# A change to a kernel

A Trainium2 kernel in raw Bass. Each change is traced through the code before it is run; then its result is given, and at the end why.

## The inputs

From the reference program:

~~~python
D_MODEL = 1024
BATCH = 1
SEQ = 512
DEPTH = 2
N_MIXERS = 2
N_MLA = (DEPTH + 1) // 2
N_HGRN = DEPTH // 2
MLA_HEADS = 8
MLA_Q_LORA = 512
MLA_KV_LORA = 256
MLA_NOPE = 128
MLA_ROPE = 64
MLA_V = 128
ROPE_BASE = 10000.0
ATTN_BLOCK = 128
HGRN_HEADS = 8
HGRN_DK = D_MODEL // HGRN_HEADS
HGRN_DV = D_MODEL // HGRN_HEADS
HGRN_CHUNK = 32
D_FF = 4 * D_MODEL
EPS = 1e-6
CHUNK = 64
Q_BLOCK = 128
A_HEADS = 8
A_LAT = 128
IDX_HEADS = 8
IDX_DIM = 64
TOPK_MAX = 256
A_Q_COLS = A_HEADS * A_LAT
A_IN_COLS = A_Q_COLS + A_LAT + IDX_HEADS * IDX_DIM + IDX_DIM + IDX_HEADS
B_HEADS = D_MODEL // 256
B_DK = D_MODEL // B_HEADS
B_DV = 2 * B_DK
B_IN_COLS = 2 * D_MODEL + 2 * (B_HEADS * B_DV)
D_FF_2 = 2816
CONV_W = 3
N_A = (DEPTH + N_MIXERS - 1) // N_MIXERS
N_B = DEPTH // N_MIXERS
_drawn_inputs = setup_inputs
def setup_inputs(seed=0):
    out = dict(first_inputs(seed))
    for name, value in second_inputs(seed + 1).items():
        if name != "x":
            out[name + "_2"] = value
    return out
def setup_inputs(seed=0):
    import zlib
    import numpy as np
    out = dict(_drawn_inputs(seed))
    spreads = {}
    factors = {'hgrn_lb_logits': 7.977,
     'norm_mix_g_2': 3.666,
     'norm_ffn_g_2': 5.184,
     'a_q_g_2': 8.0,
     'a_k_g_2': 8.0,
     'a_iq_g_2': 8.0,
     'a_ik_g_2': 8.0,
     'b_out_g_2': 8.0,
     'f_conv_b_2': 8.0}
    for name, (base, spread) in spreads.items():
        noise = np.random.default_rng([zlib.crc32(name.encode()), seed]).standard_normal(out[name].shape)
        drawn = base * np.exp(spread * noise) if base else spread * noise
        out[name] = __import__('jax').numpy.asarray(drawn.astype(out[name].dtype))
    for name, factor in factors.items():
        out[name] = (out[name] * factor).astype(out[name].dtype)
    return out
~~~

## The kernel

This version passes the check below. Parts that the changes do not touch are left out, as marked.

~~~python
from contextlib import ExitStack
import numpy as np
import concourse.bass as bass
from concourse import mybir
F32 = mybir.dt.float32
F32R = mybir.dt.float32r
I32 = mybir.dt.int32
ALU = mybir.AluOpType
ACT = mybir.ActivationFunctionType
P = 128
T = 512
TB = T // P
D = 1024
DC = D // P
# ... lines 15 to 25 left out
DSA_HEADS, DSA_LAT, IDX_HEADS, IDX_DIM = 8, 128, 8, 64
# ... lines 27 to 67 left out
    def __init__(self, sem, per=1, credit=0):
        self.sem, self.per, self.credit = sem, per, credit
    def at(self, j, i=0):
        return self.sem, i * self.per + (j + 1 + self.credit)
class Slab:
    def __init__(self, kc, units, parts):
        self.kc, self.units, self.parts = kc, units, parts
        self.loads = len(parts(0))
# ... lines 76 to 80 left out
        self.base = before.end if before else 0
# ... lines 82 to 86 left out
        self.first, at = [], 0
# ... lines 88 to 111 left out
        last = min(self.before_last, self.slabs[-1].units) if self.turns > 1 else self.before_last
# ... lines 113 to 126 left out
def program(nc, x, positions, norm_gains, mla_w_in, mla_q_norm, mla_kv_norm, mla_w_uq, mla_w_ukv, mla_w_o, hgrn_w_in,
# ... lines 128 to 130 left out
    with ExitStack() as ctx:
        def sb(name, width, dt=F32, parts=P):
# ... lines 133 to 135 left out
        def signal(name, per=1, credit=0):
            return Signal(sem(name), per, credit)
# ... lines 138 to 144 left out
        def tile(t, c, width=T):
            return t[:, bass.ds(c * width, width)]
# ... lines 147 to 150 left out
        a_hi, a_lo = sb("a_hi", DC * T, F32R), sb("a_lo", DC * T, F32R)
        g_hi, g_lo = sb("g_hi", DC * T, F32R), sb("g_lo", DC * T, F32R)
        acc = sb("acc", DC * T)
        F = sb("F", 20 * T)
# ... lines 155 to 158 left out
        ident, ones, ones_half = tab["ident"], tab["ones"], tab["ones_half"]
        inv_freq, rope_sign, eps = (tab["small"][:, k:k + 1] for k in range(3))
        zero, halves = tab["small"][:, 3:4], tab["small"][:, 4:6]
# ... lines 162 to 165 left out
        wi_tok = sb("wi_tok", TB * IDX_HEADS)
        iq_log, iq_rstd = sb("iq_log", TB * IDX_HEADS), sb("iq_rstd", TB * IDX_HEADS)
        r_log, r_square, r_col = (sb(n, TB) for n in ("r_log", "r_square", "r_col"))
# ... lines 169 to 174 left out
        tmp = [tile(F, 4), tile(F, 5)]
        psum = [ctx.enter_context(nc.psum_tensor(f"proj{b}", [P, T], F32)) for b in range(RING)]
        aux = [ctx.enter_context(nc.psum_tensor(f"aux{b}", [P, T], F32)) for b in range(4)]
        def rows(ap, width=P):
# ... lines 179 to 181 left out
        at = 0
# ... lines 183 to 223 left out
        def plain(w, k0=0, kc=DC, width=256, col=lambda i: 0):
            v = kpn(w)
            k = k0 if callable(k0) else (lambda i: k0)
            return Slab(kc, width // P, lambda i: [(0, width, v[:, bass.ds(k(i), kc), bass.ds(col(i), width)])])
        stages = []
        def stage(n, slabs):
            s = Stage(stages[-1] if stages else None, n, slabs)
            stages.append(s)
            return s
# ... lines 233 to 257 left out
        def mlp_stage(l):
            return stage(FF // D, [plain(mlp_w1[l], col=lambda i, c=c: i * D + c * 256) for c in range(4)]
                         + [plain(mlp_w2[l], k0=lambda i: i * DC, col=lambda i, c=c: c * 256) for c in range(4)])
        st_mlp = [mlp_stage(0)]
        hg_w = kpn(hgrn_w_in[0])
        st_hg = stage(HG_HEADS, [Slab(DC, 2, lambda i, a=a: [(128 * r, 128, hg_w[:, :, bass.ds(i * P + (a + r) * D, P)])
                                                            for r in range(2)]) for a in (0, 2)])
        st_hg_o = square_out(hgrn_w_o[0])
        st_mlp.append(mlp_stage(1))
        dsa_w = kpn(a_w_in_2[0])
        o1 = DSA_HEADS * DSA_LAT
# ... lines 269 to 277 stand in the diff
            up = kpn(f_w_up_2[l])
            def blocks(n, first, size):
                pairs = [Slab(DC, 2, lambda i, j=j: [(0, P, up[:, :, bass.ds(i * D + (first + j) * P, P)]),
                                                     (P, P, up[:, :, bass.ds(i * D + FF2 + (first + j) * P, P)])])
                         for j in range(size)]
                return stage(n, pairs + [plain(f_w_down_2[l], k0=lambda i: i * DC + first, kc=size,
                                               col=lambda i, c=c: c * 256) for c in range(4)])
# ... lines 285 to 288 left out
        def ret_slabs(part, h):
# ... lines 290 to 292 left out
            if part == "out":
                return [plain(b_w_out_2[0], k0=lambda i: h(i) * (RET_DV // P), kc=RET_DV // P, width=512,
                              col=lambda i, c=c: 512 * c) for c in range(2)]
# ... lines 296 to 316 left out
        sq_ready, sq_used = signal("sq_ready"), signal("sq_used")
        log_ready, rstd_ready = signal("log_ready"), signal("rstd_ready")
# ... lines 319 to 321 left out
        def log_and_exp(act):
            act.preload_act_table_set("natural_log_exp_and_others")
        class Norm:
            squares = groups_done = 0
            def __init__(self, chunks, turns=1, groups=1, matrix=ones, size=None, bank=aux[0]):
                self.chunks, self.per, self.gper = chunks, chunks * groups, groups
                self.matrix, self.bank, self.size = matrix, bank, size or chunks * P
                self.base, self.gbase = Norm.squares, Norm.groups_done
                Norm.squares += turns * self.per
                Norm.groups_done += turns * groups
            def square(self, act, src, c, g=0, i=0):
                m, n = self.base + g * self.chunks + c, len(sq)
                before = m - n + 1 if c >= n else m - c
                if before > 0:
                    act.wait_ge(sq_used.sem, i * self.per + before)
                act.activation(sq[c % n], src, ACT.Square).then_inc(sq_ready.sem, 1)
            def sum(self, pe, c, g=0, i=0):
                m = self.base + g * self.chunks + c
                if c == 0 and self.gbase + g > 0:
                    pe.wait_ge(log_ready.sem, i * self.gper + self.gbase + g)
                pe.wait_ge(sq_ready.sem, i * self.per + m + 1)
                pe.matmul(self.bank[:], self.matrix[:], sq[c % len(sq)], start=c == 0,
                          stop=c == self.chunks - 1).then_inc(sq_used.sem, 1)
            def sum_tokens(self, pe, c, column, groups):
                m, n = self.base + c, groups.shape[1]
                if c == 0:
                    pe.wait_ge(log_ready.sem, self.gbase)
                pe.wait_ge(sq_ready.sem, m + 1)
                for b in range(TB):
                    k = column(b)
                    last = pe.matmul(self.bank[:, k:k + n], sq[c % 2][:, b * P:b * P + P], groups, start=True, stop=True)
                last.then_inc(sq_used.sem, 1)
            def root(self, act, g=0, i=0, users=None, to=rstd):
                n = self.gbase + g
                if n > 0:
                    act.wait_ge(rstd_ready.sem, i * self.gper + n)
                act.wait_ge(sq_used.sem, i * self.per + self.base + (g + 1) * self.chunks)
                act.activation(log_ms, self.bank[:], ACT.Ln, bias=eps, scale=1.0 / self.size).then_inc(log_ready.sem, 1)
                act.wait_ge(log_ready.sem, i * self.gper + n + 1)
                if users is not None:
                    act.wait_ge(*users)
                act.activation(to, log_ms, ACT.Exp, scale=-0.5).then_inc(rstd_ready.sem, 1)
            def ready(self, g=0, i=0):
                return rstd_ready.sem, i * self.gper + self.gbase + g + 1
        class AddedNorm(Norm):
# ... lines 367 to 369 left out
            def square(self, act, src, c):
                n = len(self.tiles)
                if c == 0 and self.tiles is sq and self.load:
                    log_and_exp(act)
                if self.base > 0 and c == 0:
                    act.wait_ge(sq_used.sem, self.base)
                if c > n:
                    act.wait_ge(sq_used.sem, self.base + c - n)
                act.activation(self.tiles[c % n] if c else self.running, src, ACT.Square).then_inc(sq_ready.sem, 1)
                if c == self.chunks - 1 and self.tiles is not sq and self.load:
                    log_and_exp(act)
            def add(self, dve, c):
# ... lines 382 to 386 left out
            def sum(self, pe):
                if self.gbase > 0:
                    pe.wait_ge(log_ready.sem, self.gbase)
                pe.wait_ge(sq_used.sem, self.base + self.chunks - 1)
                pe.matmul(self.bank[:], ones[:], self.total, start=True, stop=True).then_inc(sq_used.sem, 1)
        class LastDirect(AddedNorm):
            def add(self, dve, c):
# ... lines 394 to 398 left out
            def sum(self, pe):
                if self.gbase > 0:
                    pe.wait_ge(log_ready.sem, self.gbase)
                pe.wait_ge(sq_used.sem, self.base + self.chunks - 2)
                pe.matmul(self.bank[:], ones[:], self.total, start=True, stop=False).then_inc(sq_used.sem, 1)
                pe.wait_ge(sq_ready.sem, self.base + self.chunks)
                pe.matmul(self.bank[:], ones[:], self.tiles[(self.chunks - 1) % len(self.tiles)], start=False,
                          stop=True).then_inc(sq_used.sem, 1)
        class PairedNorm(Norm):
# ... lines 408 to 410 left out
            def square(self, act, src, c, i):
                if c == 0:
                    act.wait_ge(sq_used.sem, i * self.per + self.base)
                if c == 3:
                    act.wait_ge(sq_used.sem, i * self.per + self.base + 1)
                act.activation(sq[c % 2] if c else self.running, src, ACT.Square).then_inc(sq_ready.sem, 1)
            def add(self, dve, c, i):
# ... lines 418 to 422 left out
            def sum(self, pe, i):
                pe.wait_ge(log_ready.sem, i * self.gper + self.gbase)
                pe.wait_ge(sq_used.sem, i * self.per + self.base + 2)
                pe.matmul(self.bank[:], ones[:], self.total, start=True, stop=False).then_inc(sq_used.sem, 1)
                pe.wait_ge(sq_ready.sem, i * self.per + self.base + 4)
                pe.matmul(self.bank[:], ones[:], sq[1], start=False, stop=True).then_inc(sq_used.sem, 1)
# ... lines 429 to 442 left out
        def open_unit(pe, st, j, i):
            pe.wait_ge(lo_split, st.done(j, i))
            if st.base + j >= RING:
                pe.wait_ge(bank_free[st.bank(j)], st.uses(j, i))
        def unit_chunk(pe, st, j, k, kc, hi, lo, k0=0):
            r = st.bank(j)
            w = slice(k * P, k * P + P)
            xh, xl = tile(hi, k0 + k), tile(lo, k0 + k)
            pe.matmul(psum[r][:], w_hi[r][:, w], xh, start=k == 0, stop=False)
            pe.matmul(psum[r][:], w_hi[r][:, w], xl, start=False, stop=False)
            last = pe.matmul(psum[r][:], w_lo[r][:, w], xh, start=False, stop=k == kc - 1)
            if k == kc - 1:
                last.then_inc(unit_done, 1)
        def unit(pe, st, j, kc, hi, lo, i=0, k0=0, ready=None):
            open_unit(pe, st, j, i)
            for k in range(kc):
                if ready:
                    pe.wait_ge(*ready(k))
                unit_chunk(pe, st, j, k, kc, hi, lo, k0)
# ... lines 462 to 487 left out
        def arrived(eng, st, j, i=0):
            eng.wait_ge(unit_done, st.done(j, i))
            return psum[st.bank(j)]
        def taken(st, j):
            return bank_free[st.bank(j)], 1
        def emptied(eng, st, j, i=0):
            eng.wait_ge(bank_free[st.bank(j)], st.uses(j, i) + 1)
# ... lines 495 to 519 left out
            def sum_in_unit(self, pe, st, j, hi, lo):
                open_unit(pe, st, j, 0)
                for k in range(DC):
                    if k == DC // 2:
                        self.norm.sum(pe)
                    unit_chunk(pe, st, j, k, DC, hi, lo)
# ... lines 526 to 536 left out
                        dve.scalar_tensor_tensor(tmp[c % 2], tile(acc, c), gain("norm", self.gain_at + c), rstd,
                                                 ALU.mult, ALU.mult).then_inc(self.scaled.sem, 1)
# ... lines 539 to 542 left out
        class Attention:
# ... lines 544 to 605 left out
            def act(self, act, i, out_hi):
                for s in range(self.n + 5):
# ... lines 608 to 612 left out
                    if s < self.n:
                        w, r = self.keys(s), slice(s % RING, s % RING + 1)
                        act.wait_ge(*self.biased.at(s, i))
                        act.activation(self.pr[s % RING][:, 0:w], self.pr[s % RING][:, 0:w], ACT.Exp,
                                       bias=(row_bias if self.row_scale else row_min)[:, r],
                                       scale=self.row_scale(s)[1] if self.row_scale else -1.0,
# ... lines 619 to 623 left out
        def causal(table, b):
            return tab[table][:, (TB - 1 - b) * P:T]
# ... lines 626 to 629 left out
        pre_mla = LateNorm("norm", 0, tile(F, 12), sq + [tmp[0]] + [tile(F, 8 + k) for k in range(4)], load=True)
# ... lines 631 to 649 left out
        class Mlp:
            def __init__(self, l):
                self.l, self.st = l, st_mlp[l]
                self.pre = LateNorm("norm", 32 * l + 16, tile(F, 8), [tile(F, 10 + k) for k in range(DC - 1)])
# ... lines 654 to 658 left out
            def pe(self, pe):
                def block(i, first):
# ... lines 661 to 666 left out
                    for m in range(DC):
                        unit(pe, self.st, DC + m, DC, g_hi, g_lo, i,
                             ready=(lambda k: self.split.low.at(k, i)) if m == 0 else None)
# ... lines 670 to 718 left out
        class OutProj:
# ... lines 720 to 728 left out
            def pe(self, pe, ready, begun=0):
                if begun:
                    pe.wait_ge(*ready(DC - 1))
# ... lines 732 to 736 left out
            def act(self, act):
                for m in range(DC):
                    bank = arrived(act, self.st, m)
                    self.post.norm.square(act, bank[:], m)
                    act.copy(tile(acc, m), bank[:]).then_inc(*taken(self.st, m))
# ... lines 742 to 749 left out
        pre_hg = LateNorm("norm", 32, tile(F, 7), [tile(F, 10 + k) for k in range(DC - 1)])
# ... lines 751 to 767 left out
        hg_u, hg_state_ready = signal("hg_u"), signal("hg_state_ready", HG_N - 1)
        hg_o, hg_y = signal("hg_o"), signal("hg_y", credit=1)
        n_hg = Norm(1, turns=HG_HEADS, bank=aux[1])
# ... lines 771 to 773 left out
        mlp.append(Mlp(1))
        pre_dsa = LateNorm("mix", 0, tile(F, 14), [tile(F, 6 + k) for k in range(DC - 1)])
        dsa_factor = tile(F, 15)
# ... lines 777 to 795 stand in the diff
        n_dq = Norm(DSA_TURN, groups=DSA_HEADS // DSA_TURN, size=DSA_LAT, bank=aux[2])
        q_ln_ready, q_rough_ready = (signal(f"q_{n}_ready", DSA_HEADS // DSA_TURN) for n in ("ln", "rough"))
        q_step = signal("q_step", 5)
        at_dsa = [Attention(DSA_TURN, 1, DSA_SCALE, [tile(F, k) for k in (10, 11, 18, 19)], sq,
                            lambda t, g=g: (q_rstds[:, g * DSA_COLS + t:g * DSA_COLS + t + 1],
                                            q_rstd_neg[:, g * DSA_COLS + t:g * DSA_COLS + t + 1]))
# ... lines 802 to 808 stand in the diff
                self.pre = LateNorm("ffn", DC * l, tile(F, 14), load=l == 1)
                self.u = [[tile(F, 6 + 2 * s + r) for r in range(2)] for s in range(2)]
                self.x = [[aux[2 * s + r][:] for r in range(2)] for s in range(2)]
                self.parts = []
                for k, (st, first, size) in enumerate(st_ffn[l]):
                    self.parts.append((st, first, size, Split(size, st.turns), shared("ffn_tap2", 2 * size, st.turns),
                                       shared("ffn_tap1", 2 * size, st.turns), shared("ffn_tap0", 2 * size, st.turns),
                                       shared("ffn_silu", size, st.turns)))
                self.last = st_ffn[l][-1]
            def h_at(self, c):
                st, _, size = self.last
# ... lines 820 to 834 left out
            def act(self, act, h_at):
                self.pre.act(act, h_at)
                l = self.l
                for st, first, size, split, tap2, tap1, tap0, silu in self.parts:
                    def block(i):
                        for j in range(size):
                            for s in range(2):
# ... lines 842 to 844 left out
                                act.activation(u, self.x[s][j % 2], ACT.Identity, bias=conv_col(l, 3, c),
                                               scale=conv_col(l, 2, c)).then_inc(tap2.sem, 1)
# ... lines 847 to 850 left out
                            act.copy(tile(g_hi, j), self.x[1][j % 2]).then_inc(split.high.sem, 1)
                    turns(act, st.turns, block)
            def dve(self, dve, then=None):
                dve.wait_ge(*self.pre.norm.ready())
# ... lines 855 to 910 left out
        def _(sp):
# ... lines 912 to 933 left out
            for b in range(TB):
                sp.wait_ge(*out_ready.at(2 * b + 1))
                sp.dma_start(out.rearrange("a t d -> (a t) d")[b * P:b * P + P, :], acc[:, b * D:b * D + D]).then_inc(stored, 16)
            sp.wait_ge(stored, 16 * TB)
# ... lines 938 to 943 stand in the diff
                        pool.wait_ge(loaded[st.slot(q)], st.loaded(q, i))
                        v = raw_view(st.slot(q), s)
                        for m in range(s.units):
                            j = st.first[q] + m
                            r = st.bank(j)
                            if st.base + j >= RING:
# ... lines 950 to 954 left out
                            nothing = zero.rearrange("p (a b) -> p a b", a=1)
# ... lines 956 to 958 left out
                                               ALU.subtract).then_inc(hi_split, 1)
                            pool.wait_ge(hi_split, st.done(j, i))
                            if n:
# ... lines 962 to 967 stand in the diff
            act.dma_start(pos_i.bitcast(I32), positions.partition_broadcast(P)).then_inc(first_in, 16)
            for k in FIRST_TABLES:
# ... lines 970 to 985 left out
            act.activation(lb[:, DC:3 * DC], lb[:, DC:3 * DC], ACT.Exp).then_inc(lb_exp.sem, 1)
# ... lines 987 to 996 left out
            def mla_heads(st, i):
                for a in range(2):
                    for j, dst in ((0, qn[2 * a]), (1, qn[2 * a + 1]), (3, kn[2 * a]), (4, vT[0]), (5, kn[2 * a + 1]), (6, vT[1])):
                        j += PAIR * a
                        bank = arrived(act, st, j)
                        act.copy(dst, bank[:]).then_inc(*taken(st, j))
                        if j in V_AFTER:
                            hh = V_AFTER[j]
                            act.wait_ge(*v_turned.at(hh, i))
                            act.copy(vtok[hh], aux[2 + hh % 2][:]).then_inc(v_ready.sem, 1)
# ... lines 1007 to 1015 left out
            def hg_gates(i):
# ... lines 1017 to 1019 left out
                act.activation(hg_logf, hg_f, ACT.Ln).then_inc(hg_logf_ready.sem, 1)
                log_and_exp(act)
                act.wait_ge(*hg_d_ready.at(0, i))
                act.activation(hg_e[0], hg_d, ACT.Exp).then_inc(hg_e_ready.sem, 1)
                act.activation(hg_e[1], hg_d, ACT.Exp, scale=-1.0).then_inc(hg_e_ready.sem, 1)
                act.activation(hg_e[2], hg_b, ACT.Exp).then_inc(hg_e_ready.sem, 1)
                act.wait_ge(*hg_d2_ready.at(0, i))
                act.activation(hg_e[3], hg_d2, ACT.Exp).then_inc(hg_e_ready.sem, 1)
            def hg_turned(i):
                act.wait_ge(*hg_v_turned.at(0, i))
                act.copy(hg_v, aux[2][:]).then_inc(hg_v_ready.sem, 1)
                act.wait_ge(*hg_k_turned.at(0, i))
                act.copy(hg_kT, aux[1][:]).then_inc(hg_kT_ready.sem, 1)
# ... lines 1033 to 1044 left out
            log_and_exp(act)
            hg_turned(HG_HEADS - 1)
            hg_normed(HG_HEADS - 1)
# ... lines 1048 to 1074 stand in the diff
                act.wait_ge(sq_used.sem, n_dq.base + (g + 1) * DSA_TURN)
                act.wait_ge(*r_factors.at(0))
                for b in range(TB):
                    last = act.activation(act_block(q_ms[:], g, b), act_block(aux[2], g, b), ACT.Identity, bias=eps,
                                          scale=r_square[:, b:b + 1])
                last.then_inc(log_ready.sem, 1)
                act.wait_ge(log_ready.sem, n_dq.gbase + g + 1)
# ... lines 1082 to 1109 stand in the diff
            ffn[0].act(act, lambda c: (bank_free[st_dsa_o.bank(c)], st_dsa_o.uses(c) + 1))
            pre_ret.act(act, ffn[0].h_at)
            def ret_head(st, i, h, last):
                for m in range(RV):
                    act.wait_ge(*ret_v_turned.at(m, h))
                    act.copy(ret_vtok.rearrange("p (b e) -> p b e", b=TB)[:, :, m * P:(m + 1) * P],
# ... lines 1116 to 1121 left out
                for m in range(RV):
                    act.wait_ge(*ret_o.at(m, h))
                    n_ret.square(act, aux[2 + m % 2][:], m, h)
                    act.copy(ret_raw[m], aux[2 + m % 2][:]).then_inc(ret_raw_ready.sem, 1)
# ... lines 1126 to 1136 left out
        def _(dve):
# ... lines 1138 to 1208 left out
            def rotate(st, j, dst, done):
                bank = arrived(dve, st, j)
                dve.tensor_tensor(tmp[0], bank[:], rope_cos, ALU.mult)
                for r in range(0, P, MLA_ROPE // 2):
                    here = slice(r, r + MLA_ROPE // 2)
                    other = r ^ (MLA_ROPE // 2)
                    last = dve.tensor_tensor(tmp[1][here, :], bank[other:other + MLA_ROPE // 2, :], rope_sin[here, :], ALU.mult)
# ... lines 1216 to 1232 left out
                at_mla.dve(dve, i, lambda t: causal("causal", t % TB), lambda hh: tile(a_lo, i * MLA_TURN + hh),
                           lambda hh: tile(a_hi, i * MLA_TURN + hh))
# ... lines 1235 to 1276 left out
            def hg_states(i):
# ... lines 1278 to 1282 left out
                for n in range(HG_N - 1):
# ... lines 1284 to 1287 left out
                    else:
                        dve.wait_ge(*hg_state_ready.at(n - 1, i))
                        last = (n + 1) * HG_CHUNK - 1
                        dve.scalar_tensor_tensor(state(n + 1), state(n), hg_dec[:, last:last + 1], u,
                                                 ALU.mult, ALU.add).then_inc(hg_state_ready.sem, 1)
            def hg_after(i):
                dve.wait_ge(*n_hg.ready(0, i))
                dve.scalar_tensor_tensor(tmp[1], aux[0][:], gain("hg_o", 0), rstd, ALU.mult, ALU.mult).then_inc(hg_y.sem, 1)
# ... lines 1296 to 1298 left out
                dve.tensor_tensor(tmp[0], tmp[1], hg_gate, ALU.mult).then_inc(s_hg.whole.sem, 1)
# ... lines 1300 to 1310 left out
            mlp[1].dve(dve, pre_dsa)
            pre_dsa.adds(dve)
            dve.wait_ge(*pre_dsa.norm.ready())
# ... lines 1314 to 1335 stand in the diff
            by_block = lambda t, g: t[:, g * DSA_COLS:(g + 1) * DSA_COLS].rearrange("p (c b) -> p c b", b=TB)
            each_head = lambda t: t.rearrange("p (c b) -> p c b", c=1).to_broadcast([P, DSA_TURN, TB])
            def q_refine(g):
# ... lines 1339 to 1344 left out
                dve.tensor_scalar(q_work[:, s], q_work[:, s], -0.5, 1.5, ALU.mult, ALU.add).then_inc(q_step.sem, 1)
# ... lines 1346 to 1350 left out
                dve.wait_ge(*q_step.at(4, g))
                dve.tensor_scalar(q_rstd_neg[:, s], q_rstds[:, s], -1.0, None, ALU.mult).then_inc(rstd_ready.sem, 1)
                dve.wait_ge(*n_dq.ready(g))
# ... lines 1354 to 1362 stand in the diff
                        q_refine(0)
                    dve.max(top8[:], score)
                    dve.drain()
                    dve.match_replace(score, top8[:], score, GONE)
                    dve.drain()
                dve.tensor_scalar(score, score, GONE / 2, NEG, ALU.is_gt, ALU.mult).then_inc(dsa_bias_ready.sem, 1)
                if b == 1:
                    dve.wait_ge(*n_key.ready())
                    dve.scalar_tensor_tensor(dsa_kT, dsa_cT, qk_gain[:], rstd, ALU.mult, ALU.mult).then_inc(key_ready.sem, 1)
# ... lines 1372 to 1377 left out
            for m in range(DC):
                bank = arrived(dve, st_dsa_o, m)
                dve.tensor_tensor(tile(hT, m), bank[:], tile(hT, m), ALU.add).then_inc(*taken(st_dsa_o, m))
# ... lines 1381 to 1384 left out
            dve.wait_ge(*pre_ret.norm.ready())
# ... lines 1386 to 1389 left out
            def ret_rotate(st, j, i, h):
                s_ret.free(dve, 0, h)
                for s, dst in ((0, ret_q), (1, ret_k)):
# ... lines 1393 to 1397 left out
                    dve.tensor_tensor(tmp[0], p1[:], ret_sin[:], ALU.mult).then_inc(ret_part.sem, 1)
                    dve.tensor_tensor(tmp[1], p0[:], ret_sin[:], ALU.mult).then_inc(*taken(st, u0))
                    dve.tensor_tensor(dst[1], p1[:], ret_cos[:], ALU.mult).then_inc(*taken(st, u1))
                    dve.wait_ge(*ret_part.at(2 * s + 1, h))
                    dve.tensor_tensor(dst[0], dst[0], tmp[0], ALU.subtract).then_inc(ret_qk_ready.sem, 1)
                    emptied(dve, st, u1, i)
                    dve.tensor_tensor(dst[1], tmp[1], dst[1], ALU.add).then_inc(ret_qk_ready.sem, 1)
# ... lines 1405 to 1467 left out
        def _(pe):
# ... lines 1469 to 1494 left out
            def mla_heads(st, i):
                for j in range(st.per):
# ... lines 1497 to 1501 left out
                    else:
                        unit(pe, st, j, MLA_KV // P, g_hi, g_lo, k0=4,
                             ready=(lambda k: s_c.low.at(4 + k)) if j == 3 else None)
# ... lines 1505 to 1513 left out
                def score(t, o, w):
# ... lines 1515 to 1594 left out
            n_hg.sum(pe, 0, 0, HG_HEADS - 2)
# ... lines 1596 to 1599 left out
            hg_output(HG_HEADS - 1)
            n_hg.sum(pe, 0, 0, HG_HEADS - 1)
            out_hg.early(pe, (3,), hg_ready)
# ... lines 1603 to 1664 stand in the diff
                if g == 0 and t == 2:
                    for q in range(DSA_HEADS - RING, DSA_HEADS):
                        emptied(pe, st_dsa, Q0 + q)
                if g == 0 and t == 3:
                    pe.wait_ge(log_ready.sem, n_dq.gbase + DSA_HEADS // DSA_TURN)
                hh, b = g * DSA_TURN + t // TB, t % TB
                return pe.matmul(o[:, 0:w], tile(acc, hh)[:, b * P:b * P + P], dsa_kT[:, 0:w], start=True, stop=True)
            for g in range(DSA_HEADS // DSA_TURN):
# ... lines 1673 to 1726 left out
            def ret_out(st, j, i, h, paired=False):
                if paired:
                    unit_pair(pe, st, j, RV, g_hi, g_lo, i, lambda k: s_ret.low.at(k, h))
                for m in range(2 if paired else 0, DC):
                    unit(pe, st, j + m, RV, g_hi, g_lo, i,
                         ready=(lambda k: s_ret.low.at(k, h)) if m == 0 else None)
# ... lines 1733 to 1770 left out
~~~

## The check

Each version is built for the chip and then run in the instruction-level simulator with its race detector on. The run must end, and the outputs must be finite and agree with the reference within bounds. A version can fail by a data race, a semaphore race, a deadlock, NaN or inf, wrong values, a read of memory that it has not written, or a refusal by the build. The simulator fills memory that was never written with NaN and refuses most reads of bytes that still belong to an earlier tile.

## Change 1, to the kernel above

~~~diff
--- before.py
+++ after.py
@@ -269,9 +269,12 @@
         o2 = o1 + DSA_LAT
         o3 = o2 + IDX_HEADS * IDX_DIM
         IDX_KW = IDX_DIM + IDX_HEADS
-        st_dsa = stage(1, [plain(a_w_in_2[0], col=lambda i, c=c: o2 + 256 * c) for c in range(2)] + [
-            Slab(DC, 2, lambda i: [(0, IDX_KW, dsa_w[:, :, o3:o3 + IDX_KW]), (IDX_KW, P - IDX_KW, dsa_w[:, :, o3:o3 + P - IDX_KW]),
-                                   (P, P, dsa_w[:, :, o1:o2])])]
+        st_dsa = stage(1, [
+            plain(a_w_in_2[0], col=lambda i: o2),
+            plain(a_w_in_2[0], width=P, col=lambda i: o2 + 2 * P),
+            Slab(DC, 1, lambda i: [(0, IDX_KW, dsa_w[:, :, o3:o3 + IDX_KW]), (IDX_KW, P - IDX_KW, dsa_w[:, :, o3:o3 + P - IDX_KW])]),
+            plain(a_w_in_2[0], width=P, col=lambda i: o2 + 3 * P),
+            plain(a_w_in_2[0], width=P, col=lambda i: o1)]
             + [plain(a_w_in_2[0], col=lambda i, c=c: 256 * c) for c in range(4)])
         st_dsa_o = square_out(a_w_out_2[0])
         def ffn_stages(l):
@@ -777,19 +780,20 @@
         idx_q, idx_k = [tile(F, 6 + c) for c in range(4)], tile(F, 10)
         idx_keys = [idx_k, tile(F, 14)]
         dsa_cT, dsa_kT, dsa_c = tile(F, 11), tile(F, 12), tile(F, 13)
-        dsa_bias = [tile(F, 14 + b) for b in range(TB)]
-        idx_rel = [tile(F, 18), tile(F, 19)]
-        wiT = tile(F, 19)
-        IK_UNIT, C_UNIT = 4, 5
-        n_iq = Norm(IDX_HEADS // 2, size=IDX_DIM, bank=aux[1])
+        dsa_bias = [None, tmp[0], tile(F, 16), tile(F, 17)]
+        idx_rel = [tile(F, 18), tile(F, 19), tile(acc, 6), tile(acc, 7)]
+        wiT = tile(F, 16)
+        IQ_UNIT, IK_UNIT, C_UNIT = (0, 1, 2, 4), 3, 5
+        r_cols, wi_cols, iq_cols = (aux[3][:, k:k + n] for k, n in ((0, TB), (32, TB * IDX_HEADS), (64, TB * IDX_HEADS)))
+        n_iq = Norm(3, size=IDX_DIM, bank=aux[3])
         n_ik = Norm(1, matrix=ones_half, size=IDX_DIM)
+        n_iq_last = Norm(1, size=IDX_DIM, bank=aux[3])
         n_key = Norm(1, bank=aux[2])
         idx_ready, key_ready = signal("idx_ready", 2), signal("key_ready")
         c_turned, c_ready = signal("c_turned"), signal("c_ready")
         wi_turned, wi_ready, wi_scaled = signal("wi_turned"), signal("wi_ready"), signal("wi_scaled")
         r_sums, r_ready, r_factors = (signal(n) for n in ("r_sums", "r_ready", "r_factors"))
-        rel_ready, rel_taken, weighted, scored = (signal(n) for n in ("rel_ready", "rel_taken", "weighted", "scored"))
-        idx_w = [tile(F, 4 * TB + k, P) for k in range(2)]
+        rel_ready, rel_taken, rel_scaled, rel_added = (signal(n) for n in ("rel_ready", "rel_taken", "rel_scaled", "rel_added"))
         dsa_bias_ready = signal("dsa_bias_ready")
         DSA_TURN = 4
         DSA_COLS = DSA_TURN * TB
@@ -802,7 +806,7 @@
                   for g in range(DSA_HEADS // DSA_TURN)]
         REL = [(b, h) for b in range(1, TB) for h in range(IDX_HEADS)]
         Q0 = 6
-        Q_AFTER = [range(0, 1), range(1, 3), range(3, 8)]
+        REL_SPLIT = {9: 2, 11: 3}
         class Ffn:
             def __init__(self, l):
                 self.l = l
@@ -938,6 +942,16 @@
         @block.gpsimd
         def _(pool):
             pool.wait_ge(first_in, FIRST_IN)
+            def rel_sums(b):
+                w = (b + 1) * P
+                for h in range(IDX_HEADS):
+                    r = (b - 1) * IDX_HEADS + h
+                    pool.wait_ge(*rel_scaled.at(r - IDX_HEADS))
+                    if h:
+                        pool.wait_ge(*rel_added.at(r - 1))
+                    pool.tensor_tensor(dsa_bias[b][:, 0:w], idx_rel[r % 4][:, 0:w],
+                                       dsa_bias[b][:, 0:w] if h else causal("admissible", b),
+                                       ALU.add).then_inc(rel_added.sem, 1)
             for st in stages:
                 def split(i):
                     for q, s in enumerate(st.slabs):
@@ -962,6 +976,8 @@
                                 pool.tensor_tensor(lo[:, 0:n], src[:, 0:n], hi[:, 0:n].bitcast(F32), ALU.subtract)
                             pool.tensor_tensor(lo[:, n:], src[:, n:], hi[:, n:].bitcast(F32),
                                                ALU.subtract).then_inc(lo_split, 1)
+                            if st is st_dsa and j in REL_SPLIT:
+                                rel_sums(REL_SPLIT[j])
                 turns(pool, st.turns, split)
         @block.scalar
         def _(act):
@@ -1048,27 +1064,50 @@
             out_hg.act(act)
             mlp[1].act(act, post_hg.added.at)
             pre_dsa.act(act, mlp[1].post.added.at, dsa_factor)
-            for g in range(4):
-                emptied(act, st_dsa, g)
+            by_head = lambda t, h0, h1: t.rearrange("p (b h) -> p b h", b=TB)[:, :, h0:h1]
+            def iq_root(n, h0, h1):
+                act.wait_ge(sq_used.sem, n.base + n.chunks)
+                act.activation(by_head(iq_log[:], h0, h1), by_head(iq_cols, h0, h1), ACT.Ln, bias=eps,
+                               scale=1.0 / IDX_DIM).then_inc(log_ready.sem, 1)
+                act.wait_ge(log_ready.sem, n.gbase + 1)
+                act.activation(by_head(iq_rstd[:], h0, h1), by_head(iq_log[:], h0, h1), ACT.Exp,
+                               scale=-0.5).then_inc(rstd_ready.sem, 1)
+            def rel_relu(r):
+                w = (REL[r][0] + 1) * P
+                if r >= 4:
+                    act.wait_ge(*rel_added.at(r - 4))
+                act.wait_ge(*rel_ready.at(r))
+                act.activation(idx_rel[r % 4][:, 0:w], aux[r % 2][:, 0:w], ACT.Relu).then_inc(rel_taken.sem, 1)
+            def rel_scale(r):
+                b, h = REL[r]
+                w, c = (b + 1) * P, b * IDX_HEADS + h
+                if r == IDX_HEADS:
+                    act.wait_ge(*wi_scaled.at(0))
+                act.wait_ge(*rel_taken.at(r))
+                act.activation(idx_rel[r % 4][:, 0:w], idx_rel[r % 4][:, 0:w], ACT.Identity, bias=zero,
+                               scale=wi_tok[:, c:c + 1]).then_inc(rel_scaled.sem, 1)
+            for g in range(3):
+                emptied(act, st_dsa, IQ_UNIT[g])
                 n_iq.square(act, idx_q[g], g)
+            act.wait_ge(*r_sums.at(0))
+            act.activation(r_log[:], r_cols, ACT.Ln, bias=eps, scale=1.0 / D).then_inc(r_ready.sem, 1)
             emptied(act, st_dsa, IK_UNIT)
             n_ik.square(act, idx_k, 0)
-            act.wait_ge(*r_sums.at(0))
-            act.activation(r_log[:], aux[3][:, 0:TB], ACT.Ln, bias=eps, scale=1.0 / D).then_inc(r_ready.sem, 1)
-            act.wait_ge(sq_used.sem, n_iq.base + n_iq.chunks)
-            act.activation(iq_log[:], aux[1][:, 0:TB * IDX_HEADS], ACT.Ln, bias=eps,
-                           scale=1.0 / IDX_DIM).then_inc(log_ready.sem, 1)
-            act.wait_ge(log_ready.sem, n_iq.gbase + 1)
-            act.activation(iq_rstd[:], iq_log[:], ACT.Exp, scale=-0.5).then_inc(rstd_ready.sem, 1)
-            act.wait_ge(*wi_turned.at(0))
-            act.copy(wi_tok[:], aux[3][:, 0:TB * IDX_HEADS]).then_inc(wi_ready.sem, 1)
+            iq_root(n_iq, 0, 6)
+            act.copy(wi_tok[:], wi_cols).then_inc(wi_ready.sem, 1)
             n_ik.root(act)
+            emptied(act, st_dsa, IQ_UNIT[3])
+            n_iq_last.square(act, idx_q[3], 0)
+            rel_relu(0)
+            rel_relu(1)
+            iq_root(n_iq_last, 6, 8)
+            for r in range(2, IDX_HEADS):
+                rel_relu(r)
             act.wait_ge(*r_ready.at(0))
             act.activation(r_square[:], r_log[:], ACT.Exp, scale=-1.0).then_inc(r_ready.sem, 1)
             act.activation(r_col[:], r_log[:], ACT.Exp, scale=-0.5).then_inc(r_ready.sem, 1)
             emptied(act, st_dsa, C_UNIT)
             n_key.square(act, dsa_cT, 0)
-            act.wait_ge(*wi_scaled.at(0))
             act_block = lambda t, g, b: t[:, g * DSA_COLS:(g + 1) * DSA_COLS].rearrange("p (c b) -> p c b", b=TB)[:, :, b:b + 1]
             def q_root(g):
                 s = slice(g * DSA_COLS, (g + 1) * DSA_COLS)
@@ -1082,28 +1121,32 @@
                 act.activation(q_log[:, s], q_ms[:, s], ACT.Ln).then_inc(q_ln_ready.sem, 1)
                 act.wait_ge(*q_ln_ready.at(g))
                 act.activation(q_rough[:, s], q_log[:, s], ACT.Exp, scale=-0.5).then_inc(q_rough_ready.sem, 1)
-            for r, (b, h) in enumerate(REL):
-                w = (b + 1) * P
-                if r >= 2:
-                    act.wait_ge(*weighted.at(r - 2))
-                c = b * IDX_HEADS + h
-                act.activation(idx_w[r % 2], ident[:], ACT.Identity, bias=zero, scale=wi_tok[:, c:c + 1])
-                act.wait_ge(*rel_ready.at(r))
-                act.activation(idx_rel[r % 2][:, 0:w], aux[r % 2][:, 0:w], ACT.Relu).then_inc(rel_taken.sem, 1)
-                if r == IDX_HEADS // 2:
+            def q_take(q):
+                bank = arrived(act, st_dsa, Q0 + q)
+                n_dq.square(act, bank[:], q % DSA_TURN, q // DSA_TURN)
+                if q == 6:
+                    act.wait_ge(*rel_added.at(len(REL) - 1))
+                act.copy(tile(acc, q), bank[:]).then_inc(*taken(st_dsa, Q0 + q))
+            for h in range(IDX_HEADS):
+                rel_relu(IDX_HEADS + h)
+                rel_scale(IDX_HEADS + h)
+                if h == 4:
                     act.wait_ge(*c_turned.at(0))
                     act.copy(dsa_c, aux[2][:]).then_inc(c_ready.sem, 1)
-                if r == IDX_HEADS - 1:
-                    act.preload_act_table_set("natural_log")
-                    n_key.root(act, users=idx_ready.at(1))
-                    log_and_exp(act)
-                if h == IDX_HEADS - 1:
-                    for q in Q_AFTER[b - 1]:
-                        bank = arrived(act, st_dsa, Q0 + q)
-                        n_dq.square(act, bank[:], q % DSA_TURN, q // DSA_TURN)
-                        act.copy(tile(acc, q), bank[:]).then_inc(*taken(st_dsa, Q0 + q))
-                        if q == DSA_TURN:
-                            q_root(0)
+            act.preload_act_table_set("natural_log")
+            n_key.root(act, users=idx_ready.at(1))
+            log_and_exp(act)
+            q_take(0)
+            q_take(1)
+            for h in range(IDX_HEADS):
+                rel_relu(2 * IDX_HEADS + h)
+                rel_scale(2 * IDX_HEADS + h)
+                if h == 3:
+                    q_take(2)
+            for q in range(3, DSA_HEADS):
+                q_take(q)
+                if q == DSA_TURN:
+                    q_root(0)
             q_root(1)
             for g in range(DSA_HEADS // DSA_TURN):
                 at_dsa[g].act(act, 0, lambda hh, g=g: tile(g_hi, g * DSA_TURN + hh))
@@ -1314,22 +1357,33 @@
             def dsa_take(g, dst):
                 bank = arrived(dve, st_dsa, g)
                 dve.tensor_tensor(dst, bank[:], dsa_factor, ALU.mult).then_inc(*taken(st_dsa, g))
-            for g in range(4):
-                dsa_take(g, idx_q[g])
+            for g in range(3):
+                dsa_take(IQ_UNIT[g], idx_q[g])
             bank = arrived(dve, st_dsa, IK_UNIT)
             for r in range(2):
                 there = slice(r * IDX_DIM, (r + 1) * IDX_DIM)
                 dve.tensor_tensor(idx_k[there, :], bank[0:IDX_DIM, :], dsa_factor[there, :], ALU.mult)
             dve.scalar_tensor_tensor(wiT[0:IDX_HEADS, :], bank[IDX_DIM:IDX_KW, :], IDX_SCALE, dsa_factor[0:IDX_HEADS, :],
                                      ALU.mult, ALU.mult).then_inc(*taken(st_dsa, IK_UNIT))
-            dsa_take(C_UNIT, dsa_cT)
-            dve.wait_ge(*wi_ready.at(0))
-            dve.wait_ge(*n_iq.ready())
-            dve.tensor_tensor(wi_tok[:], wi_tok[:], iq_rstd[:], ALU.mult).then_inc(wi_scaled.sem, 1)
             dve.wait_ge(*n_ik.ready())
             for r in (1, 0):
                 dve.scalar_tensor_tensor(idx_keys[r], idx_k, iqk_halves[:, r:r + 1], rstd, ALU.mult,
                                          ALU.mult).then_inc(idx_ready.sem, 1)
+            dsa_take(IQ_UNIT[3], idx_q[3])
+            dve.wait_ge(*wi_ready.at(0))
+            dve.wait_ge(*n_iq_last.ready())
+            dve.tensor_tensor(wi_tok[:], wi_tok[:], iq_rstd[:], ALU.mult).then_inc(wi_scaled.sem, 1)
+            dve.wait_ge(*wi_scaled.at(0))
+            for h in range(IDX_HEADS):
+                dve.wait_ge(*rel_taken.at(h))
+                if h:
+                    dve.wait_ge(*rel_added.at(h - 1))
+                c = IDX_HEADS + h
+                dve.scalar_tensor_tensor(dsa_bias[1][:, 0:2 * P], idx_rel[h % 4][:, 0:2 * P], wi_tok[:, c:c + 1],
+                                         dsa_bias[1][:, 0:2 * P] if h else causal("admissible", 1), ALU.mult,
+                                         ALU.add).then_inc(rel_added.sem, 1)
+                if h == 5:
+                    dsa_take(C_UNIT, dsa_cT)
             dve.wait_ge(*r_ready.at(2))
             dve.tensor_scalar(r_square[:], r_square[:], 1.0 / DSA_LAT, None, ALU.mult).then_inc(r_factors.sem, 1)
             dve.wait_ge(*r_factors.at(0))
@@ -1354,9 +1408,7 @@
             for b in range(1, TB):
                 w = (b + 1) * P
                 score = dsa_bias[b][:, 0:w]
-                dve.wait_ge(*weighted.at(b * IDX_HEADS - 1))
-                dve.tensor_tensor(score, aux[3][:, 0:w], causal("admissible", b), ALU.add).then_inc(scored.sem, 1)
-                dve.wait_ge(*scored.at(b - 1))
+                dve.wait_ge(*rel_added.at(b * IDX_HEADS - 1))
                 rounds = TOPK // 8
                 for n in range(rounds):
                     if b == TB - 1 and n == rounds - 2:
@@ -1603,62 +1655,71 @@
             out_hg.pe(pe, hg_ready, 4)
             mlp[1].pe(pe)
             units_together(pe, st_dsa, range(3), pre_dsa, 0)
-            pre_dsa.sum_in_unit(pe, st_dsa, 3, a_hi, a_lo)
+            pre_dsa.sum_in_unit(pe, st_dsa, IK_UNIT, a_hi, a_lo)
             for b in range(TB):
-                last = pe.matmul(aux[3][:, b:b + 1], pre_dsa.norm.total[:, b * P:b * P + P], ones[:, 0:1], start=True, stop=True)
+                last = pe.matmul(r_cols[:, b:b + 1], pre_dsa.norm.total[:, b * P:b * P + P], ones[:, 0:1], start=True, stop=True)
             last.then_inc(r_sums.sem, 1)
-            def iq_sums(cs):
-                for c in cs:
-                    n_iq.sum_tokens(pe, c, lambda b: b * IDX_HEADS + 2 * c, halves)
-            open_unit(pe, st_dsa, IK_UNIT, 0)
-            for k in range(DC):
-                if k == DC // 2:
-                    iq_sums((0, 1))
-                unit_chunk(pe, st_dsa, IK_UNIT, k, DC, a_hi, a_lo)
-            iq_sums((2, 3))
-            open_unit(pe, st_dsa, C_UNIT, 0)
-            for k in range(DC):
-                if k == DC // 2:
-                    pe.wait_ge(*r_ready.at(0))
-                    emptied(pe, st_dsa, IK_UNIT)
-                    for b in range(TB):
-                        last = pe.transpose(aux[3][:, b * IDX_HEADS:(b + 1) * IDX_HEADS], wiT[0:IDX_HEADS, b * P:b * P + P],
-                                            ident[0:IDX_HEADS, 0:IDX_HEADS])
-                    last.then_inc(wi_turned.sem, 1)
-                    n_ik.sum(pe, 0)
-                unit_chunk(pe, st_dsa, C_UNIT, k, DC, a_hi, a_lo)
-            pe.wait_ge(*idx_ready.at(1))
             def q_sums(c):
                 if c == DSA_TURN:
                     pe.wait_ge(log_ready.sem, n_dq.gbase + 1)
                 n_dq.sum_tokens(pe, c, lambda b: c * TB + b, ones[:, 0:1])
-            def weigh(r):
+            def rel_score(r):
                 b, h = REL[r]
                 w = (b + 1) * P
-                pe.wait_ge(*rel_taken.at(r))
-                if h == 0 and b >= 2:
-                    pe.wait_ge(*scored.at(b - 2))
-                pe.matmul(aux[3][:, 0:w], idx_w[r % 2], idx_rel[r % 2][:, 0:w], start=h == 0,
-                          stop=h == IDX_HEADS - 1).then_inc(weighted.sem, 1)
-            for r, (b, h) in enumerate(REL):
-                w = (b + 1) * P
+                if r >= 2:
+                    pe.wait_ge(*rel_taken.at(r - 2))
                 pe.matmul(aux[r % 2][:, 0:w], idx_q[h // 2][:, b * P:b * P + P], idx_keys[h % 2][:, 0:w],
                           start=True, stop=True).then_inc(rel_ready.sem, 1)
-                if h:
-                    weigh(r - 1)
-                if r == IDX_HEADS // 2:
+            open_unit(pe, st_dsa, IQ_UNIT[3], 0)
+            for k in range(DC):
+                if k == 2:
+                    pe.wait_ge(*r_ready.at(0))
+                    emptied(pe, st_dsa, IK_UNIT)
+                    for b in range(TB):
+                        pe.transpose(wi_cols[:, b * IDX_HEADS:(b + 1) * IDX_HEADS],
+                                     wiT[0:IDX_HEADS, b * P:b * P + P], ident[0:IDX_HEADS, 0:IDX_HEADS])
+                    for c in range(3):
+                        n_iq.sum_tokens(pe, c, lambda b, c=c: 64 + b * IDX_HEADS + 2 * c, halves)
+                if k == 5:
+                    n_ik.sum(pe, 0)
+                unit_chunk(pe, st_dsa, IQ_UNIT[3], k, DC, a_hi, a_lo)
+            open_unit(pe, st_dsa, C_UNIT, 0)
+            for k in range(DC):
+                unit_chunk(pe, st_dsa, C_UNIT, k, DC, a_hi, a_lo)
+                if k == 2:
+                    pe.wait_ge(*idx_ready.at(1))
+                if k == 3:
+                    emptied(pe, st_dsa, IQ_UNIT[3])
+                    pe.wait_ge(*wi_ready.at(0))
+                    n_iq_last.sum_tokens(pe, 0, lambda b: 64 + b * IDX_HEADS + 6, halves)
+                if k >= 2:
+                    rel_score(k - 2)
+            rel_score(6)
+            rel_score(7)
+            open_unit(pe, st_dsa, Q0, 0)
+            for k in range(DC):
+                unit_chunk(pe, st_dsa, Q0, k, DC, a_hi, a_lo)
+                rel_score(IDX_HEADS + k)
+                if k == 4:
                     emptied(pe, st_dsa, C_UNIT)
                     turn_block(pe, aux[2], dsa_cT).then_inc(c_turned.sem, 1)
-                if h == IDX_HEADS - 1:
-                    weigh(r)
-                if r == IDX_HEADS - 1:
+            open_unit(pe, st_dsa, Q0 + 1, 0)
+            for k in range(DC):
+                if k == 2:
                     pe.wait_ge(*c_ready.at(0))
                     n_key.sum(pe, 0)
-                if h == IDX_HEADS - 1:
-                    for q in Q_AFTER[b - 1]:
-                        unit(pe, st_dsa, Q0 + q, DC, a_hi, a_lo)
-                        if q:
-                            q_sums(q - 1)
+                unit_chunk(pe, st_dsa, Q0 + 1, k, DC, a_hi, a_lo)
+            q_sums(0)
+            for q in (2, 3):
+                open_unit(pe, st_dsa, Q0 + q, 0)
+                for k in range(DC):
+                    unit_chunk(pe, st_dsa, Q0 + q, k, DC, a_hi, a_lo)
+                    if k % 2:
+                        rel_score(2 * IDX_HEADS + (q - 2) * (DC // 2) + k // 2)
+                q_sums(q - 1)
+            for q in range(4, DSA_HEADS):
+                unit(pe, st_dsa, Q0 + q, DC, a_hi, a_lo)
+                q_sums(q - 1)
             q_sums(DSA_HEADS - 1)
             pe.wait_ge(*key_ready.at(0))
             def dsa_score(g, t, o, w):
~~~

### Trace

1. Hunks in order.
 - Stage: `st_dsa` units become iq 0,1,2, ik 3, iq 4, c 5, q 6 to 13.
 - Names: `dsa_bias` is tmp[0], F16, F17; `idx_rel` has four slots F18, F19, acc6, acc7; `wiT` is F16; aux[3] is cut into columns 0, 32, 64; `n_iq` becomes three chunks plus `n_iq_last`; new `rel_scaled`, `rel_added`; the weighing through PE is gone.
 - Constants: `REL_SPLIT = {9: 2, 11: 3}`.
 - Pool: `rel_sums(2)` after unit 9 and `rel_sums(3)` after unit 11.
 - ACT: `iq_root`, `rel_relu`, `rel_scale`, `q_take`, new order.
 - DVE: new takes, the b=1 sum, one wait before top-k.
 - PE: new interleaving.

2. Units and columns. Two units for o2..o2+255, one at o2+256, the ik slab of 72+56=128 columns, one at o2+384, one at o1, then 4×2. That is 14, with `Q0 = 6`. Heads 6 and 7 come from unit 4, matching `IQ_UNIT` and the column `64 + b * IDX_HEADS + 6`. The DMA slot bookkeeping is left out, but takes its units from each Slab.

3. Does PE write aux[3] while ACT reads it? Row sums give `r_sums`; ACT reads `r_cols` and increments `r_ready`; PE waits `r_ready.at(0)` before the transposes. PE then sums three chunks; `iq_root` waits `n.base + n.chunks`, reads, and `wi_ready` follows the copy. `n_iq_last.sum_tokens` is preceded by `pe.wait_ge(*wi_ready.at(0))`. The removed `wi_turned` wait is covered: the transposes precede the `sq_used` matmuls, and the Trainium skill's TensorE page says matmuls start and end in program order. `start=True` clears bits, not data, per its PSUM page, and each column group is one matmul. Ordered.

4. Norm counts. Creation order is n_iq 3, n_ik 1, n_iq_last 1, n_key 1; ACT squares and PE sums follow that order. `log_ready` rises in the same order. `n_ik.square` waits for all three iq sums, and PE has only needed `r_ready.at(0)`, issued earlier on ACT, plus the IK bank emptied. No cycle.

5. Storage. F16 holds `wiT` until the transposes; Pool's first write follows `rel_scaled`, which follows `wi_scaled`, `wi_ready` and those transposes. `idx_keys[1]` on F14 follows `n_ik.ready`, whose sum is on PE after the row sums. acc6 and acc7 get Q copies only after `rel_added.at(len(REL) - 1)`, 24. `dsa_factor` F15 is no longer overwritten, so the late C take reads it intact. tmp[0] inside the left-out attention lines cannot be seen.

6. Deadlock around Pool? `rel_sums(2)` stops Pool after unit 9 is split. Scores 8 to 15 sit in unit 6, already split. ACT needs c_turned (unit 6, k=4), then `n_key.sum` in unit 7; both units are split. Unit 10's bank is freed by `q_take(0)`. `rel_sums(3)` needs scores 16 to 23, in units 8 and 9; PE's `rel_taken(16)` for score 18 follows `q_take(0)` and `q_take(1)`. `q_take(2)` needs unit 8, whose scores are 16 to 19, relued by h=3. Free of cycles.

7. The values of `rel_added`. DVE adds 8 (r=0..7), then Pool adds 8 and 8. Is Pool's first increment ordered after DVE's eighth? In `rel_sums(2)`, h=0, r=8: `pool.wait_ge(*rel_scaled.at(r - IDX_HEADS))` asks for 1. The other wait, `if h: pool.wait_ge(*rel_added.at(r - 1))`, is skipped. So no direct wait for 8.

8. Follow the indirect paths. `rel_scaled` reaches 1 after ACT's `rel_relu(8)` and `rel_scale(8)`. `rel_relu(8)` waits `rel_added.at(4)`, 5, and `rel_ready.at(8)`. PE's score 8 waits `rel_taken.at(6)`, an ACT increment. `rel_scale(8)` waits `wi_scaled` and its own `rel_taken`. Before it on ACT stands `emptied(act, st_dsa, C_UNIT)`, given by `dsa_take(C_UNIT, dsa_cT)` at h == 5. That orders DVE h=0..5 only. DVE h=6 and h=7 come after the take and nobody waits for them here.

9. Can Pool's own split supply the order? Reaching unit 9 frees weights of an earlier unit. The printed conditions concern `loaded`, splits and ring reuse; the reuse wait itself is left out, but it belongs to the weight slot, and PE never waits on `rel_added` before Pool gets there.

10. Consequence in numbers. DVE has made 6 increments. Pool's r=8 may make the seventh. DVE h=7 waits `rel_added.at(6)`, 7, meant for h=6, because h=7 reads `dsa_bias[1]` as h=6 wrote it. Seven can come from Pool instead. The Trainium skill's VectorE page says in-order issue does not make a same-engine read after write safe, so this wait is needed. Likewise ACT's `rel_relu(10)` waits 7 before overwriting acc6, which DVE h=6 reads. Pool's r=9 waits 9, and its surplus cannot mend the earlier ambiguity.

11. Does timing hide it? After the C take, DVE has two 256-wide operations, while ACT still squares 512 columns, relus and scales and Pool then adds 384 columns. Values would probably be right, but that is speed, not an edge. A detector following semaphore order sees two concurrent increments and a wait either can meet.

12. Remaining places. b=2 to b=3 is ordered: both sums run on Pool, and r=16 needs ACT's `rel_relu(16)` at `rel_added` 13; Pool's h=7 of b=2 precedes it in the same queue. The operands of Pool's `tensor_tensor` are all SBUF. aux[0] and aux[1] reuse is gated by `rel_taken.at(r - 2)`.

13. Weighing: the single unclosed place is `rel_added` at r=8, where two engines increment with no order while DVE h=7 and `rel_relu(10)` count on 7. It is structural, although the data would usually come out right. The forecast is a semaphore race, met before any wrong value.

Verdict before the run: it fails with a semaphore race (chance of passing: 24 in 100).

### Result

The version deadlocked.

~~~text
DeadlockException: Deadlock detected!
simulate(): machine quiescent with 19 timeline(s) still parked — deadlock:
  core 0 I-12480: parked on SemWait { wait: SyncWait { sync_type: semaphore, id: 183, ant_name: Some("r_ready"), wait_mode: sem_ge_imm, wait_value: Some(1), wait_reg: None }, receive_overhead_ns: 12 }
  core 0 I-1529: parked on SemWait { wait: SyncWait { sync_type: semaphore, id: 104, ant_name: Some("unit_done"), wait_mode: sem_ge_imm, wait_value: Some(216), wait_reg: None }, receive_overhead_ns: 35 }
  core 0 I-341: parked on SemWait { wait: SyncWait { sync_type: semaphore, id: 103, ant_name: Some("lo_split"), wait_mode: sem_ge_imm, wait_value: Some(221), wait_reg: None }, receive_overhead_ns: 0 }
  core 0 I-3471: parked on SemWait { wait: SyncWait { sync_type: semaphore, id: 121, ant_name: Some("sq_used"), wait_mode: sem_ge_imm, wait_value: Some(87), wait_reg: None }, receive_overhead_ns: 8 }
[cut]
~~~

## Trying a fix

ACT parks at `sq_used` 87. `sq` has two tiles, so `n_iq.square` for c=2 asks for base + 1, the first `n_iq` sum. PE makes that sum at k == 2 of `IQ_UNIT[3]`, after `r_ready.at(0)`, the message's 1; ACT raises `r_ready` only after the three squares. The change set this cycle up by putting the squares before `r_log` and the sums behind its wait. `unit_done` 216 and `lo_split` 221 are likely Pool and the loads queued behind PE; the message is cut. Repair: read the row sums before the squares, so aux[3] stays guarded. Step 13's separate race is real too: Pool's r=8 may supply the seventh `rel_added`, so Pool must wait for DVE's eight.

~~~diff
--- before.py
+++ after.py
@@ -948,6 +948,5 @@
                     r = (b - 1) * IDX_HEADS + h
                     pool.wait_ge(*rel_scaled.at(r - IDX_HEADS))
-                    if h:
-                        pool.wait_ge(*rel_added.at(r - 1))
+                    pool.wait_ge(*rel_added.at(r - 1))
                     pool.tensor_tensor(dsa_bias[b][:, 0:w], idx_rel[r % 4][:, 0:w],
                                        dsa_bias[b][:, 0:w] if h else causal("admissible", b),
@@ -1087,9 +1086,9 @@
                 act.activation(idx_rel[r % 4][:, 0:w], idx_rel[r % 4][:, 0:w], ACT.Identity, bias=zero,
                                scale=wi_tok[:, c:c + 1]).then_inc(rel_scaled.sem, 1)
+            act.wait_ge(*r_sums.at(0))
+            act.activation(r_log[:], r_cols, ACT.Ln, bias=eps, scale=1.0 / D).then_inc(r_ready.sem, 1)
             for g in range(3):
                 emptied(act, st_dsa, IQ_UNIT[g])
                 n_iq.square(act, idx_q[g], g)
-            act.wait_ge(*r_sums.at(0))
-            act.activation(r_log[:], r_cols, ACT.Ln, bias=eps, scale=1.0 / D).then_inc(r_ready.sem, 1)
             emptied(act, st_dsa, IK_UNIT)
             n_ik.square(act, idx_k, 0)
~~~

`r_sums` follows unit 3 and needs none of the `n_iq` squares, so `r_ready` rises, PE sums chunk 0 and the third square proceeds. Pool's unconditional wait asks for 8 at r=8 and 16 at r=16; DVE's eight sums need only scores 0 to 7 and units already split, so no new cycle appears. The remaining risk is storage in left-out lines, chiefly tmp[0] as `dsa_bias[1]` during attention, and a semaphore race elsewhere. Chance of passing: 80 in 100.

The patched version passed the check.

The pass confirms that the cycle is gone; the patched version was not run on a chip. The patch cures it; the first two squares now also await `r_sums`, though just the third had to. Pool's new wait was never tested alone. "putting the squares before `r_log`" is false: they stood there already; the sums' new wait is what changed. DVE's sums also need `wi_scaled`, not "only scores 0 to 7".

## Why change 1 failed

A wait cannot be met by work that itself needs a later entry of the waiting engine's in-order queue. The rule comes from the code's waits and from the Trainium skill's PSUM page, which calls the ScalarE queue strict FIFO, so a chip would hang too (not run). That there are two tiles rests on `sq[c % 2]`. Before the change, `iq_sums((0, 1))` wrote aux[1] during the ik unit with no `r_ready` wait ahead.

The trace in hindsight. Step 4 went wrong. Its order of squares and sums holds, but it also said "PE has only needed `r_ready.at(0)`, issued earlier on ACT ... No cycle." It checked `n_ik.square`, whose wait is for all three sums, but not the third `n_iq.square`, which stands before the Ln. Step 3 had already quoted the `r_ready` wait ahead of the sums. Step 6 looked for deadlock around Pool only.

Steps 7 to 10 found a different weakness: DVE and Pool both increment `rel_added` without the needed order. The failing run stopped before that place, and the patched version orders it, so no run reported that race. Step 13's "the single unclosed place" is false, and the verdict's semaphore race was the wrong forecast: the cycle that step 4 missed was a second open place, and it came first.

To carry over. When a change puts work behind a new wait, look on the engine that raises the awaited signal for every wait that needs that work, directly or through another engine. Evaluate the ring-reuse waits in a helper for every trip, here the third square over two `sq` tiles. The signal must stand before each such wait in that engine's queue.
